# A change to a kernel

A Trainium2 kernel in Tile. Each change is traced through the code before it is run; then its result is given, and at the end why.

## The inputs

From the reference program:

~~~python
D_MODEL = 1024
BATCH = 1
SEQ = 512
DEPTH = 1
GRID_W = 64
CTX_LEN = 256
N_ADA = 9
FFN_HIDDEN = 2816
D_HYENA = 512
HYENA_N_PROJ = 3
SHORT_CONV_W = 3
FILTER_EMB_BANDS = 16
FILTER_EMB_DIM = 1 + 2 * FILTER_EMB_BANDS
FILTER_HIDDEN = 64
FILTER_INNER = 2
FILTER_OUT_SCALE = 0.02 * FILTER_HIDDEN ** -0.5
DECAY_TARGET = 1e-2
FAST_DECAY_PCT = 0.3
SLOW_DECAY_PCT = 1.5
N_DIFF_HEADS = 4
DIFF_HEAD_DIM = 64
D_DIFF = N_DIFF_HEADS * 2 * DIFF_HEAD_DIM
D_MIX = D_HYENA + D_DIFF
D_IN = HYENA_N_PROJ * D_HYENA + 3 * D_DIFF
ROPE_BASE = 10000.0
Q_BLOCK = 128
RMS_EPS = 1e-6
SUBLN_EPS = 1e-5
kernel_name = 'hybrid_hyena_diffattn_dit_layer'
_drawn_inputs = setup_inputs
def setup_inputs(seed: int = 0) -> dict:
    key = jax.random.key(seed)
    ks = jax.random.split(key, 24)
    def nrm(k, shape, s):
        return s * jax.random.normal(k, shape, jnp.float32)
    return {
        'x': nrm(ks[0], (BATCH, SEQ, D_MODEL), 1.0),
        'c': nrm(ks[1], (BATCH, D_MODEL), 1.0),
        'ctx': nrm(ks[2], (BATCH, CTX_LEN, D_MODEL), 1.0),
        'c_ctx': nrm(ks[3], (D_MODEL,), 1.0),
        'ada_w': nrm(ks[4], (DEPTH, D_MODEL, N_ADA * D_MODEL), 0.5 * D_MODEL ** -0.5),
        'ada_b': nrm(ks[5], (DEPTH, N_ADA * D_MODEL), 0.01),
        'norm_g': 1.0 + nrm(ks[6], (DEPTH, 3, D_MODEL), 0.02),
        'ffn_w_gate': nrm(ks[7], (DEPTH, 2, D_MODEL, FFN_HIDDEN), D_MODEL ** -0.5),
        'ffn_w_up': nrm(ks[8], (DEPTH, 2, D_MODEL, FFN_HIDDEN), D_MODEL ** -0.5),
        'ffn_w_down': nrm(ks[9], (DEPTH, 2, FFN_HIDDEN, D_MODEL), FFN_HIDDEN ** -0.5),
        'w_in': nrm(ks[10], (DEPTH, D_MODEL, D_IN), D_MODEL ** -0.5),
        'w_out': nrm(ks[11], (DEPTH, D_MIX, D_MODEL), D_MIX ** -0.5),
        'hyena_conv_w': nrm(ks[12], (DEPTH, SHORT_CONV_W, HYENA_N_PROJ * D_HYENA), SHORT_CONV_W ** -0.5),
        'hyena_conv_b': nrm(ks[13], (DEPTH, HYENA_N_PROJ * D_HYENA), 0.01),
        'filt_w1': nrm(ks[14], (DEPTH, FILTER_EMB_DIM, FILTER_HIDDEN), FILTER_EMB_DIM ** -0.5),
        'filt_b1': nrm(ks[15], (DEPTH, FILTER_HIDDEN), 0.1),
        'filt_w_inner': nrm(ks[16], (DEPTH, FILTER_INNER, FILTER_HIDDEN, FILTER_HIDDEN), FILTER_HIDDEN ** -0.5),
        'filt_b_inner': nrm(ks[17], (DEPTH, FILTER_INNER, FILTER_HIDDEN), 0.1),
        'filt_sin_freq': 1.0 + nrm(ks[18], (DEPTH, FILTER_HIDDEN), 0.02),
        'filt_w_out': nrm(ks[19], (DEPTH, FILTER_HIDDEN, 2 * D_HYENA), FILTER_OUT_SCALE),
        'hyena_bias': nrm(ks[20], (DEPTH, D_HYENA), 1.0),
        'diff_lambda': nrm(ks[21], (DEPTH, 4, DIFF_HEAD_DIM), 0.1),
        'diff_subln_g': 1.0 + nrm(ks[22], (DEPTH, 2 * DIFF_HEAD_DIM), 0.02),
        'final_g': 1.0 + nrm(ks[23], (D_MODEL,), 0.02),
    }
def setup_inputs(seed=0):
    import zlib
    import numpy as np
    out = dict(_drawn_inputs(seed))
    spreads = {}
    factors = {'ada_b': 3.94,
     'norm_g': 5.761,
     'hyena_conv_b': 8.0,
     'filt_w1': 2.822,
     'filt_b1': 8.0,
     'filt_b_inner': 8.0,
     'filt_sin_freq': 8.0,
     'filt_w_out': 2.951,
     'diff_subln_g': 64.0,
     'final_g': 8.087,
     'diff_lambda': 8.0}
    for name, (base, spread) in spreads.items():
        noise = np.random.default_rng([zlib.crc32(name.encode()), seed]).standard_normal(out[name].shape)
        drawn = base * np.exp(spread * noise) if base else spread * noise
        out[name] = __import__('jax').numpy.asarray(drawn.astype(out[name].dtype))
    for name, factor in factors.items():
        out[name] = (out[name] * factor).astype(out[name].dtype)
    return out
~~~

## The kernel

This version passes the check below. Parts that the changes do not touch are left out, as marked.

~~~python
import math
import numpy as np
import concourse.bass as bass
import concourse.tile as tile
from concourse import mybir
from concourse.masks import make_identity
from concourse._compat import with_exitstack
from contextlib import ExitStack
F32 = mybir.dt.float32
F32R = mybir.dt.float32r
AF = mybir.ActivationFunctionType
ALU = mybir.AluOpType
AX = mybir.AxisListType
PSUM = bass.MemoryType.PSUM
P = 128
D = 1024
KT = D // P
TL = 512
TC = 256
TT = TL + TC
FF = 2816
# ... lines 22 to 28 stand in the diff
DH = 512
HC = 256
NL = 512
HEADS = 4
EPS = 1e-6
SUB_EPS = 1e-5
LAM_INIT = 0.8 - 0.6 * math.exp(0.0)
ARENA_R, ARENA_R2, ARENA_F = 28672, 8192, 18496
GAP = 64
R2_AT = ARENA_R + GAP
# ... lines 39 to 47 left out
Gv Z G G Z G Z Z Z G Z Z Z G Cg I0 Dg I0 I1 T0 T0 I1 S0 Cg Dgv T0 C S0 C Cg C X0 S0 T1 T1 S1g X0 S0 T1 Y0 Q0
# ... lines 49 to 64 left out
class Arena:
# ... lines 66 to 70 left out
    def extend(self, ap, at, words):
        self.parts.append((at, at + words, ap))
        self.free = sorted(self.free + [(at, at + words, 0)])
    def view(self, a, b):
# ... lines 75 to 77 left out
        raise MemoryError("block across parts")
    def get(self, words, at=None):
        words = (words + 7) // 8 * 8
        small = words < SMALL and self.zone > 0
        best = None
        segs = self.free
        runs = []
        for s, e, t in segs:
            if runs and runs[-1][-1][1] == s:
                runs[-1].append((s, e, t))
            else:
                runs.append([(s, e, t)])
        for run in runs:
            lo, hi = run[0][0], run[-1][1]
            if hi - lo < words:
                continue
            for start in (lo, hi - words):
                t = max(tt for s, e, tt in run if s < start + words and e > start)
                inside = start >= self.words - self.zone and self.zone > 0
                key = (small != inside, hi - lo != words, t)
                if best is None or key < best[0]:
                    best = (key, start)
        if at is not None:
            cover = sum(max(0, min(e, at + words) - max(s, at)) for s, e, _ in segs)
            best = (None, at) if cover == words else None
        if best is None:
            raise MemoryError(f"arena: no {words} words in {segs}")
        a, b = best[1], best[1] + words
        rest = []
        for s, e, t in segs:
            if e <= a or s >= b:
                rest.append((s, e, t))
                continue
            if s < a:
                rest.append((s, a, t))
            if e > b:
                rest.append((b, e, t))
        self.free = sorted(rest)
        self.low = min(self.low, sum(e - s for s, e, _ in self.free))
        return Block(self, a, b)
    def put(self, *blocks):
        for b in blocks:
            ar = b.arena
            ar.clock += 1
            ar.free = sorted(ar.free + [(b.a, b.b, ar.clock)])
# ... lines 123 to 125 left out
    def v(self, *dims):
        n = math.prod(dims)
        assert n <= self.b - self.a
        ap = self.arena.view(self.a, self.a + n)
        if len(dims) == 1:
            return ap
        names = "abcde"[:len(dims)]
        kw = {x: d for x, d in zip(names[1:], dims[1:])}
        return ap.rearrange(f"p ({' '.join(names)}) -> p {' '.join(names)}", **kw)
class Ring:
    def __init__(self, arena, n, words):
        self.blocks = [arena.get(words) for _ in range(n)]
        self.i = 0
    def next(self):
        self.i += 1
        return self.blocks[(self.i - 1) % len(self.blocks)]
@with_exitstack
def dit_layer(ctx: ExitStack, tc: tile.TileContext, a, out):
    nc = tc.nc
# ... lines 145 to 155 stand in the diff
        s = PC[name][0] + i
        return prm[:, s:s + n]
    ident = const.tile([P, P], F32, name="ident")
    make_identity(nc, ident)
    ones_d = const.tile([P, P], F32, name="ones_d")
    V.memset(ones_d, 1.0 / D)
    ones_e = const.tile([P, P], F32, name="ones_e")
    V.memset(ones_e, 1.0 / P)
    eps_t = const.tile([P, 2], F32, name="eps_t")
    V.memset(eps_t[:, 0:1], EPS)
# ... lines 166 to 173 left out
    A = Arena(const.tile([P, ARENA_F], F32, name="arena_f"), ARENA_F, ZONE_F)
    R = Arena(const.tile([P, ARENA_R], F32R, name="arena_r"), ARENA_R)
    sL_b, sC_b = A.get(KT * TL), A.get(KT * TC)
    sL, sC = sL_b.v(KT, TL), sC_b.v(KT, TC)
    def s_seg(seg):
        t0, n, st = seg
        return sL[:, :, t0:t0 + n] if st == 0 else sC[:, :, t0 - TL:t0 - TL + n]
    r_raw, r_h, r_l = Ring(A, 2, 2048), Ring(R, 3, 1024), Ring(R, 3, 1024)
    aux = {"lo": V, "ew": G}
    def take(parts, word):
        name = word.rstrip("gvp")
        aux["plain"] = "p" in word[len(name):]
        aux["lo"], aux["ew"] = G if "g" in word[len(name):] else V, V if "v" in word[len(name):] else G
        next(parts[name])
        aux["lo"], aux["ew"] = V, G
    def split(hi, lo, src, eng=V):
        S.copy(hi, src)
        eng.tensor_tensor(out=lo, in0=src, in1=hi.bitcast(F32), op=ALU.subtract)
    def stream(src, width=1024):
        raw = r_raw.next()
        nc.sync.dma_start(raw.v(2 * width), src)
        res = []
        for c in range(2):
            h, l = r_h.next().v(width), r_l.next().v(width)
            split(h, l, raw.v(2, width)[:, c, :], aux["lo"])
            res.append((h, l))
        return res
    def mm3(out_, lh, ll, rh, rl, start, stop):
        T.matmul(out_, lh, rh, start=start, stop=False)
        T.matmul(out_, lh, rl, start=False, stop=False)
        T.matmul(out_, ll, rh, start=False, stop=stop)
    def finish_mods(j, st, src):
        s0 = PC["ada_b"][0] + 8 * j
        V.tensor_tensor(out=mod[:, st, j, :], in0=src, in1=prm[:, s0:s0 + 8], op=ALU.add)
        if j % 3 == 1:
            n = j // 3
            V.scalar_tensor_tensor(out=gsc[:, st, n, :], in0=mod[:, st, j, :], scalar=1.0,
                                   in1=pc("g", 8 * n, 8), op0=ALU.add, op1=ALU.mult)
        if j in (2, 8):
            V.tensor_scalar(out=hg[:, st, j // 8, :], in0=mod[:, st, j, :], scalar1=0.5, scalar2=None, op0=ALU.mult)
    def first_mods(ring, slots, rows):
        banks = []
        def products():
            for i in range(KT):
                t = bank1(f"ada_a{i}")
                banks.append(t)
                for c in range(2):
                    h, l = slots[c]
                    w = ring.next().v(1024)
# ... lines 223 to 226 left out
                    else:
                        split(h, l, w, aux["lo"])
                    for k in range(4):
                        for vec, x in terms:
                            T.matmul(t[0:4, 0:256], vec[:, 4 * c + k, :], x[:, 256 * k:256 * k + 256],
                                     start=c + k == 0 and x is terms[0][1], stop=c + k == 4 and x is terms[-1][1])
                    yield
        def places():
            for i in range(KT):
                t = banks[i]
                row, red_b = rows.next().v(256)[0:4], A.get(8)
                red = red_b.v(2, 4)[:, :, 0:2]
                S.copy(row, t[0:4, 0:256])
                for j in range(2):
                    T.transpose(t[:, 256 + 4 * j:260 + 4 * j], row[:, P * j:P * j + P], ident[0:4, 0:4])
                V.tensor_reduce(out=red, in_=t[:, 256:264].rearrange("p (j h s) -> p j s h", j=2, h=2),
                                axis=AX.X, op=ALU.add)
                for j in range(2):
                    V.tensor_scalar(out=mod[:, :, j, i], in0=red[:, j, :], scalar1=pc("ada_b", 8 * j + i),
                                    scalar2=None, op0=ALU.add)
                V.tensor_scalar(out=gsc[:, :, 0, i], in0=mod[:, :, 1, i], scalar1=1.0, scalar2=pc("g", i),
                                op0=ALU.add, op1=ALU.mult)
                A.put(red_b)
                yield
        return products(), places()
# ... lines 252 to 270 stand in the diff
                for st in streams:
                    acc, sc = acc_b[st].v(D), cs[:, k, st:st + 1]
                    if k == 0:
# ... lines 274 to 285 stand in the diff
        e = eps_t[:, eps_col:eps_col + 1]
        S.activation(r, mean_ps, AF.Abs_reciprocal_sqrt, bias=e)
        V.scalar_tensor_tensor(out=t, in0=mean_ps, scalar=e, in1=r, op0=ALU.add, op1=ALU.mult)
        V.scalar_tensor_tensor(out=t, in0=t, scalar=-0.5, in1=r, op0=ALU.mult, op1=ALU.mult)
        V.scalar_tensor_tensor(out=r, in0=t, scalar=1.5, in1=r, op0=ALU.add, op1=ALU.mult)
        tmp.put(tb)
        return rb
    def rms_sum(seg, n_add=KT, tmp=A, eng=V):
        s, n = s_seg(seg), seg[1]
        acc_b, sq = tmp.get(n), [tmp.get(n) for _ in range(2)]
        S.activation(acc_b.v(n), s[:, 0, :], AF.Square)
        for k in range(1, KT):
            S.activation(sq[k % 2].v(n), s[:, k, :], AF.Square)
            if k < n_add:
                eng.tensor_tensor(out=acc_b.v(n), in0=acc_b.v(n), in1=sq[k % 2].v(n), op=ALU.add)
        return [acc_b] + (sq if n_add == KT else [sq[(KT - 1) % 2], sq[KT % 2]]), n_add
    def rms_rinv(seg, name, blocks, n_add, tmp=A):
        n = seg[1]
        m = bank1(f"ms_{name}")[:, :n]
        left = KT - n_add
        for i, b in enumerate(blocks[:1 + left]):
            T.matmul(m, ones_d, b.v(n), start=i == 0, stop=i == left)
        A.put(*blocks)
        return rinv_of(m, 0, n, tmp)
    def modulate(seg, nidx, uh, ul, k, y, rb):
        t0, n, st = seg
        sc, sh = gsc[:, st, nidx, k:k + 1], mod[:, st, 3 * nidx, k:k + 1]
        hi, lo = uh[:, k, t0:t0 + n], ul[:, k, t0:t0 + n]
        V.scalar_tensor_tensor(out=y, in0=s_seg(seg)[:, k, :], scalar=sc, in1=rb.v(n), op0=ALU.mult, op1=ALU.mult)
        S.activation(hi, y, AF.Identity, bias=sh)
        if aux["lo"] is V:
            V.scalar_tensor_tensor(out=lo, in0=y, scalar=sh, in1=hi.bitcast(F32), op0=ALU.add, op1=ALU.subtract)
        else:
            G.tensor_scalar(out=y, in0=y, scalar1=1.0, scalar2=sh, op0=ALU.mult, op1=ALU.add)
            G.tensor_tensor(out=lo, in0=y, in1=hi.bitcast(F32), op=ALU.subtract)
    def adaln(seg, nidx, u, name):
        n = seg[1]
        sums = rms_sum(seg)
        yield
        rb = rms_rinv(seg, name, *sums)
        yield
        ys = Ring(A, 3, n)
        for k in range(KT):
            y = ys.next().v(n)
            modulate(seg, nidx, *u(), k, y, rb)
            if k == KT - 1:
                A.put(rb, *ys.blocks)
# ... lines 333 to 350 left out
    def combine(t, lo, hi):
        eb = A.get(2 * HC)
        e = eb.v(2 * HC)
        S.copy(e, t[0])
        V.tensor_tensor(out=lo, in0=t[1], in1=e, op=ALU.add)
        V.tensor_tensor(out=hi, in0=e, in1=t[1], op=ALU.subtract)
        A.put(eb)
    flt = {}
    def filter_mlp():
        half = NL // 2
        flt["w"], h_b, h2_b = A.get(2 * DH), A.get(NL), A.get(half)
        tmp_b = [A.get(half) for _ in range(2)] + [A.get(3 * P)]
# ... lines 363 to 368 left out
        for i in range(3):
            z = bank1(f"flt_z{i}")[:, :half]
            T.matmul(z, ws[:, i, :], h, start=True, stop=True)
# ... lines 372 to 378 left out
            if i < 2:
                S.activation(h, x, AF.Sin)
            else:
                for j in range(2):
                    S.activation(h_b.v(2, half)[:64, j, :], x[64 * j:64 * j + 64], AF.Sin)
# ... lines 384 to 386 left out
    def filter_spectrum():
        m_b = [[R.get(1024, A_AT + 4096 + (2 * i + j) * 1024) for j in range(2)] for i in range(2)]
        fw = [[b.v(1024) for b in x] for x in m_b]
        raw = r_raw.blocks[1]
        nc.sync.dma_start(raw.v(2048), a["dft"][0])
        for i in range(2):
            split(fw[i][0], fw[i][1], raw.v(2, 1024)[:, i, :])
# ... lines 394 to 396 left out
        dec_r, hd_r, t_r, sp_r = Ring(A, 2, HC), Ring(A, 2, 2 * HC), Ring(A, 2, HC), Ring(A, 1, 4 * HC)
        for half in range(2):
            for lt in range(4):
                dec = dec_r.next().v(HC)
                nc.gpsimd.dma_start(dec, a["decay"][half, lt])
                hd = hd_r.next().v(2, HC)
                hp = bank1(f"flt_o{half}{lt}").rearrange("p (d c) -> p d c", d=2)
                T.matmul(hp, h[:, lt * P:(lt + 1) * P], wo[:, half], start=True, stop=True)
# ... lines 405 to 408 left out
                for i, op in enumerate((ALU.add, ALU.subtract)):
                    t = t_r.next().v(HC)
                    aux["ew"].tensor_tensor(out=t, in0=hd[:, 0, :], in1=hd[:, 1, :], op=op)
                    split(s_b[i][0].v(4, HC)[:, lt, :], s_b[i][1].v(4, HC)[:, lt, :], t)
                if half and lt == 3:
                    A.put(flt["h"], flt["w"], *dec_r.blocks, *hd_r.blocks, *t_r.blocks)
                yield
            for ft in range(2):
                t = dft_fwd(fw, lambda par, trig, m: [b.v(4, HC)[:, 2 * par + m, :] for b in s_b[trig]],
                            ft, [bank1(f"dft_k{half}{ft}{i}") for i in range(2)])
                sp_b = sp_r.next()
# ... lines 420 to 422 left out
                if half and ft:
                    A.put(*sp_r.blocks, *s_b[0], *s_b[1], *m_b[0], *m_b[1])
                yield
    def ffn(idx, n_tok, segs, tail_segs, u_b, uh, ul, places, wd_at, side, before_last, first):
        act_b = Ring(A, 2, n_tok)
        f0 = 0
        for g, nf in enumerate(GROUPS):
            last = g == len(GROUPS) - 1
            ah_b, al_b = [R.get(nf * n_tok, x) for x in places(g, nf)]
            ah, al = ah_b.v(nf, n_tok), al_b.v(nf, n_tok)
            for fi in range(nf):
                if f0 + fi < N_FIRST:
                    for _ in first:
                        pass
                    split(ah[:, fi, :], al[:, fi, :], late["act"].v(N_FIRST, n_tok)[:, fi, :])
# ... lines 438 to 441 left out
                t = bank2(f"gu{idx}{g}{fi}")
                pg, pu = t[:, 0:n_tok], t[:, 512:512 + n_tok]
                for m, pp in enumerate((pg, pu)):
                    wh, wl = [w.rearrange("p (k f) -> p k f", k=KT) for w in wgt[m]]
                    for t0, n, _ in segs:
                        for k in range(KT):
                            mm3(pp[:, t0:t0 + n], wh[:, k, :], wl[:, k, :],
                                uh[:, k, t0:t0 + n], ul[:, k, t0:t0 + n], k == 0, k == KT - 1)
                act = act_b.next().v(n_tok)
                S.activation(act, pg, AF.Silu)
                V.tensor_tensor(out=act, in0=pu, in1=act, op=ALU.mult)
                split(ah[:, fi, :], al[:, fi, :], act)
                side(f0 + fi)
            if last:
                A.put(*act_b.blocks)
            def down(i, wh, wl, d, seg):
                t0, n, st = seg
                t = bank1(f"dn{idx}{g}{i}{d}")[:, :n]
                for f in range(nf):
                    mm3(t, wh[:, f, :], wl[:, f, :], ah[:, f, t0:t0 + n], al[:, f, t0:t0 + n], f == 0, f == nf - 1)
                dst = s_seg(seg)[:, d, :]
                V.scalar_tensor_tensor(out=dst, in0=t, scalar=hg[:, st, idx, d:d + 1], in1=dst,
                                       op0=ALU.mult, op1=ALU.add)
            wsrc = [a["wd"][(f0 * P * D + dp * nf * P * 256):(f0 * P * D + (dp + 1) * nf * P * 256)]
                    .rearrange("(p x) -> p x", p=P) for dp in range(4)]
            if not last:
                for dp in range(4):
                    wgt = stream(wsrc[dp], nf * P)
                    for d2 in range(2):
                        wh, wl = [w.rearrange("p (f d) -> p f d", f=nf) for w in wgt[d2]]
                        d = 2 * dp + d2
                        for i, seg in enumerate(segs):
                            down(i, wh, wl, d, seg)
                A.put(ah_b, al_b)
            else:
                A.put(*u_b)
                wd_b = [R.get(nf * D, wd_at + i * nf * D) for i in range(2)]
                wdh, wdl = [b.v(4, 2, nf, P) for b in wd_b]
                for dp in range(4):
                    raw = r_raw.next()
                    nc.sync.dma_start(raw.v(2 * nf * P), wsrc[dp])
                    split(wdh[:, dp], wdl[:, dp], raw.v(2, nf, P))
                after = before_last()
                for i, seg in enumerate(tail_segs):
                    for d in range(KT):
                        if i and d == 0:
                            yield
                        down(i, wdh[:, d // 2, d % 2], wdl[:, d // 2, d % 2], d, seg)
# ... lines 490 to 494 left out
            f0 += nf
    def macaron1(u_b, uh, ul, pre, act_b, side, steps):
        NP0 = GROUPS1[0]
        x_b = [R.get(1024, A_AT + 12 * 2 * HT), R.get(1024, R2_AT + 6144), R.get(1024, R2_AT + 7168)]
        slots = [(b.v(2, 512)[:, 0, :], b.v(2, 512)[:, 1, :])
                 for b in x_b + r_h.blocks[::-1] + r_l.blocks[::-1]]
        NS = len(slots)
        ab = R.get(2 * 4 * TT, R2_AT)
        acts = {}
        def act_views(nf):
            return [ab.v(2, 4, TT)[:, i, 0:nf, :] for i in range(2)]
        acts[0] = act_views(NP0)
        ah, al = acts[0]
        for f in range(NP0):
            if f == 0:
                pg, pu = [t[:, :TT] for t in pre]
            else:
                wgt = stream(a["wgu0"][f])
                pg, pu = bank2(f"g0{f}")[:, :TT], bank2(f"u0{f}")[:, :TT]
                for m, pp in enumerate((pg, pu)):
                    wh, wl = [w.rearrange("p (k f) -> p k f", k=KT) for w in wgt[m]]
                    for t0, n, _ in (SEG_L, SEG_C):
# ... lines 517 to 527 stand in the diff
        b11, b12, b21, b22 = blk(0, 0), blk(0, 1), blk(1, 0), blk(1, 1)
# ... lines 529 to 561 stand in the diff
        for g, nf in enumerate(GROUPS1):
            last = g == len(GROUPS1) - 1
            if g:
                for pr in range(nf // 2):
                    for m in range(2):
                        units.append(a["wgu1"][(f0 - NP0) // 2 + pr, m])
                        order += [("p", (g, pr, m, j), len(units) - 1) for j in range(7)]
            n_d = min(KT, 2048 // (nf * P))
            for d in range(KT):
                if d % n_d == 0:
                    at = f0 * P * D + d * nf * P * P
                    units.append(a["wd1"][at:at + n_d * nf * P * P].rearrange("(p x) -> p x", p=P))
                order.append(("d", (g, nf, d, d % n_d), len(units) - 1))
            f0 += nf
        raws = {}
        def load(u):
            if u < len(units):
                raws[u] = r_raw.next()
                nc.sync.dma_start(raws[u].v(2048)[:, :units[u].shape[1]], units[u])
        s_r = [A.get(512) for _ in range(2)]
        sv = [b.v(512) for b in s_r]
        def source(i):
            kind, arg, u = order[i]
            if kind == "d":
                g, nf, d, dd = arg
                return raws[u].v(2048)[:, dd * nf * P:(dd + 1) * nf * P], []
            a11, a12, a21, a22 = [raws[u].v(4, 512)[:, k, :] for k in range(4)]
            j = arg[3]
            src = (a11, sv[1], a21, sv[0], a12, a22, sv[1])[j]
            sums = {1: [(sv[0], a21, a22, ALU.add), (sv[1], sv[0], a11, ALU.subtract)],
                    2: [(a21, a11, a21, ALU.subtract)], 6: [(sv[1], a12, sv[1], ALU.subtract)]}.get(j, [])
            return src, sums
# ... lines 594 to 597 left out
        def cast(i):
            u = order[i][2]
            if i == 0 or order[i - 1][2] != u:
                load(u + 1)
            src = source(i)[0]
            S.copy(slots[i % NS][0][:, :src.shape[1]], src)
        def low(i):
            src = source(i)[0]
            h, l = [w[:, :src.shape[1]] for w in slots[i % NS]]
            V.tensor_tensor(out=l, in0=src, in1=h.bitcast(F32), op=ALU.subtract)
# ... lines 608 to 616 stand in the diff
                terms = ((wh, bh), (wh, bl), (wl, bh))
# ... lines 618 to 668 stand in the diff
            for f in fs:
                mm3(t, wh[:, f, :], wl[:, f, :], ah[:, f, t0:t0 + n], al[:, f, t0:t0 + n], f == fs[0], f == fs[-1])
            return t
        def after_down(t, d, seg):
            dst = s_seg(seg)[:, d, :]
            V.scalar_tensor_tensor(out=dst, in0=t, scalar=hg[:, seg[2], 0, d:d + 1], in1=dst, op0=ALU.mult, op1=ALU.add)
        LA = NS - 1
        load(0)
        for i in range(LA):
# ... lines 678 to 690 stand in the diff
            if kind == "p":
# ... lines 692 to 728 stand in the diff
    SEG_L, SEG_C = (0, TL, 0), (TL, TC, 1)
    SEG_A, SEG_B = (0, TL // 2, 0), (TL // 2, TL // 2, 0)
    S.activation(cs.rearrange("p k s -> p s k"), pc("c", 0, 16).rearrange("p (s k) -> p s k", s=2), AF.Silu)
    split(cs4[:, :, 0:2], cs4[:, :, 2:4], cs)
    S.copy(cs0[:, :, 0:2], cs)
# ... lines 734 to 740 stand in the diff
        spare = r_raw.blocks[1]
        ada_ring.blocks += [Block(A, spare.a + i * 1024, spare.a + (i + 1) * 1024) for i in range(2)]
        y_r = [Ring(E, 2, TL), Ring(E, 2, TC)]
        slots = [(r_h.blocks[2].v(1024), r_l.blocks[2].v(1024)), [b.v(KT * TT)[:, KT * TT - 1024:] for b in u_b]]
        first = {}
        def load_x():
            for i in range(2):
                nc.sync.dma_start(sL[:, 4 * i:4 * i + 4, :], a["xT"][:, 4 * i:4 * i + 4, :])
                yield
            nc.sync.dma_start(sC, a["ctxT"])
            yield
        def first_norm(i):
            seg = (SEG_L, SEG_C)[i]
            sums = rms_sum(seg, tmp=E, eng=aux["ew"])
            yield
            rb = rms_rinv(seg, f"a{i}", *sums, tmp=E)
            yield
            for k in range(KT):
                y = y_r[i].next().v(seg[1])
# ... lines 760 to 764 left out
        def first_tile(i):
            t0, n, _ = (SEG_L, SEG_C)[i]
            for k in range(KT):
                for m in range(2):
                    if m not in first:
                        first[m] = bank2(f"gu0{m}")
                    wh, wl = first["w"][m]
                    mm3(first[m][:, t0:t0 + n], wh[:, k, :], wl[:, k, :], uh[:, k, t0:t0 + n], ul[:, k, t0:t0 + n],
                        k == 0, k == KT - 1)
                yield
        prods, places = first_mods(ada_ring, slots, rows)
        parts = {"x": load_x(), "A": prods, "M": places, "P": filter_mlp(), "R0": first_norm(0), "R1": first_norm(1),
                 "E": first_weights(), "f0": first_tile(0), "f1": first_tile(1), "B": spec}
        for word in START.split():
            take(parts, word)
        for name, g in parts.items():
            assert name == "B" or next(g, 0) == 0, name
    R.extend(ctx.enter_context(tc.tile_pool(name="late", bufs=1)).tile([P, ARENA_R2], F32R, name="arena_r2"),
             R2_AT, ARENA_R2)
    steps = ada_steps(ADA)
    def side(f):
        for _ in range(SIDE[f] if f < len(SIDE) else 0):
# ... lines 787 to 793 stand in the diff
    u_b = [R.get(KT * TT, U_AT + i * KT * TT) for i in range(2)]
    uh, ul = u_b[0].v(KT, TT), u_b[1].v(KT, TT)
    def proj(pp, h, l, t0, n):
        h, l = [w.rearrange("p (k f) -> p k f", k=KT) for w in (h, l)]
        for k in range(KT):
            mm3(pp, h[:, k, :], l[:, k, :], uh[:, k, t0:t0 + n], ul[:, k, t0:t0 + n], k == 0, k == KT - 1)
    yhy_d = dram.tile([4, P, TL], F32, name="yhy_d")
    def hy_tile(i, wgt, dst):
        t = bank1(f"hy_ps{i}")
        proj(t, wgt[0], wgt[1], 0, TL)
        w0 = PC["conv_w"][0]
        S.activation(dst, t, AF.Identity, scale=prm[:, w0 + 12 + i:w0 + 13 + i], bias=pc("conv_b", i))
        V.scalar_tensor_tensor(out=dst[:, 1:], in0=t[:, :TL - 1], scalar=prm[:, w0 + i:w0 + i + 1],
                               in1=dst[:, 1:], op0=ALU.mult, op1=ALU.add)
        V.scalar_tensor_tensor(out=dst[:, :TL - 1], in0=t[:, 1:], scalar=prm[:, w0 + 24 + i:w0 + 25 + i],
                               in1=dst[:, :TL - 1], op0=ALU.mult, op1=ALU.add)
    dft_b = {}
    def dft_load():
        for n, at in (("e", A_AT), ("o", A_AT + 4096), ("t", A_AT + 6144)):
            dft_b[n] = [R.get(1024, at), R.get(1024, at + 1024)]
        raw = r_raw.next()
        nc.sync.dma_start(raw.v(2048), a["dft"][0])
        for i, n in enumerate("eo"):
            split(dft_b[n][0].v(1024), dft_b[n][1].v(1024), raw.v(2, 1024)[:, i, :], aux["lo"])
        yield
        raw = r_raw.next()
        nc.sync.dma_start(raw.v(2048)[:, 0:1024], a["dft"][1][:, 0:1024])
        split(dft_b["t"][0].v(1024), dft_b["t"][1].v(1024), raw.v(2048)[:, 0:1024], aux["lo"])
        yield
    hy = {0: {}, 1: {}}
    def hy_in(half):
# ... lines 825 to 827 left out
        for c2 in range(2):
            ct = 2 * half + c2
            x_b = [A.get(TL) for _ in range(2)]
# ... lines 831 to 837 left out
    def hy_fwd(half):
# ... lines 839 to 842 left out
        for e in range(2):
            t = bank1(f"ut{half}{e}")
            for lt in range(2):
                for c2 in range(2):
                    T.transpose(t[:, lt * HC + c2 * P:lt * HC + (c2 + 1) * P],
                                uc[:, c2, e, lt * P:(lt + 1) * P], ident)
            split(ut_b[0].v(2, 2 * HC)[:, e], ut_b[1].v(2, 2 * HC)[:, e], t)
        yield
        h["t"] = []
        for ft in range(2):
            fw = [[b.v(1024) for b in dft_b[n]] for n in "eo"]
            t = bank2(f"dft_u{half}{ft}")
# ... lines 855 to 859 left out
    def hy_spec(half):
# ... lines 861 to 863 left out
        for ft in range(2):
            k_b, u_b2 = [A.get(4 * HC) for _ in range(2)]
# ... lines 866 to 872 left out
            for i in range(2):
# ... lines 874 to 876 left out
                V.tensor_tensor(out=us[:, i, 0, :], in0=tm[:, 0, 0, :], in1=tm[:, 0, 1, :], op=ALU.subtract)
# ... lines 878 to 880 left out
            V.tensor_tensor(out=gf[:, 1, :], in0=yf[:, 0, :], in1=yf[:, 1, :], op=ALU.subtract)
            split(gh[:, ft], gl[:, ft], gf, aux["lo"])
# ... lines 883 to 892 left out
    def hy_out(half):
# ... lines 894 to 897 left out
        for c2 in range(2):
# ... lines 899 to 901 left out
            t = bank1(f"y_ps{ct}").rearrange("p (e m) -> p e m", e=2)
# ... lines 903 to 925 left out
    def rotated(t, x):
# ... lines 927 to 929 left out
        S.copy(raw, t)
        V.tensor_tensor(out=x, in0=t, in1=rope[:, 0, :], op=ALU.mult)
        V.stream_shuffle(sw, raw, mask)
        aux["ew"].tensor_tensor(out=sw, in0=sw, in1=rope[:, 1, :], op=ALU.mult)
        V.tensor_tensor(out=x, in0=x, in1=sw, op=ALU.add)
        A.put(raw_b, sw_b)
    def qk(hd):
# ... lines 937 to 940 left out
        t = bank1(f"q_ps{hd}")
# ... lines 942 to 945 left out
        heads[hd].append(A.get(TT))
        k = heads[hd][1].v(TT)
        t, tc_ = bank1(f"k_ps{hd}"), bank1(f"kc_ps{hd}")[:, :TC]
# ... lines 949 to 951 left out
        S.copy(k[:, TL:], tc_)
        yield
    def values(c):
# ... lines 955 to 958 left out
        for t2 in range(3):
            t = bank1(f"v_ps{c}{t2}").rearrange("p (a f) -> p a f", a=2)
# ... lines 961 to 965 left out
            split(vh[:, 2 * t2:2 * t2 + 2, :], vl[:, 2 * t2:2 * t2 + 2, :], t)
            yield
    def stack_qk(hd):
        q, k = heads[hd][0].v(TL), heads[hd][1].v(TT)
        stk[hd] = [R.get(2048, STK_AT[hd] + 2048 * s) for s in range(2)]
        for s in range(2):
            b = stk[hd][s].v(2048)
            qt, k1, k2 = b[:, 0:TL], b[:, TL:TL + TT], b[:, TL + TT:]
            r, o = slice(64 * s, 64 * s + 64), slice(64 - 64 * s, 128 - 64 * s)
            S.copy(qt[r], q[r])
            V.tensor_tensor(out=qt[o], in0=q[r], in1=qt[r].bitcast(F32), op=ALU.subtract)
            S.copy(k1[r], k[r])
            V.tensor_tensor(out=k2[r], in0=k[r], in1=k1[r].bitcast(F32), op=ALU.subtract)
# ... lines 979 to 983 left out
    def lam_prep():
# ... lines 985 to 988 left out
        V.tensor_tensor(out=lp, in0=lam_in[:, :, 0, :], in1=lam_in[:, :, 1, :], op=ALU.mult)
        V.tensor_reduce(out=l8[:, 0:2], in_=lp, axis=AX.X, op=ALU.add)
        S.activation(l8[:, 2:4], l8[:, 0:2], AF.Exp)
        late["nlam"] = l8[:, 4:5]
        V.scalar_tensor_tensor(out=late["nlam"], in0=l8[:, 3:4], scalar=-LAM_INIT, in1=l8[:, 2:3],
                               op0=ALU.add, op1=ALU.subtract)
        late["p"] = [Ring(A, 4, TT), Ring(A, 2, TT)]
        late["a"] = [R.get(1024, R2_AT + 6144 + 1024 * i) for i in range(2)]
        late["z"] = Ring(A, 4, 8)
        yield
    pr, zs = {}, {}
    def scores(hd, qt):
        z = zs[hd, qt] = late["z"].next().v(8)
        pr[hd, qt] = []
        for s in range(2):
            b = stk[hd][s].v(2048)
            qs, kh, kl = b[:, qt * P:(qt + 1) * P], b[:, TL:TL + TT], b[:, TL + TT:]
            sc = bank2(f"sc{hd}{qt}{s}")
            for b in range(2):
                o = sc[:, 512 * b:512 * b + 384]
                T.matmul(o, qs, kh[:, 384 * b:384 * b + 384], start=True, stop=False)
                T.matmul(o, qs, kl[:, 384 * b:384 * b + 384], start=False, stop=True)
            scv = sc.rearrange("p (b w) -> p b w", b=2)[:, :, :384]
            V.tensor_reduce(out=z[:, 4 + s:5 + s], in_=scv, axis=AX.XY, op=ALU.max)
            V.tensor_scalar(out=z[:, 6 + s:7 + s], in0=z[:, 4 + s:5 + s], scalar1=-scale, scalar2=None,
                            op0=ALU.mult)
            pt = late["p"][s].next()
            S.activation(pt.v(2, 384), scv, AF.Exp, scale=scale, bias=z[:, 6 + s:7 + s],
                         accum_out=z[:, s:s + 1])
            pr[hd, qt].append(pt.v(TT))
# ... lines 1019 to 1021 left out
    def weights(hd, qt):
        z, (p0, p1) = zs[hd, qt], pr[hd, qt]
        V.reciprocal(z[:, 2:4], z[:, 0:2])
        V.tensor_tensor(out=z[:, 3:4], in0=z[:, 3:4], in1=late["nlam"], op=ALU.mult)
# ... lines 1026 to 1032 left out
    def attend(hd, half):
        vh, vl = [b.v(6, 256) for b in v_b[hd // 2]]
        e = slice((hd % 2) * P, (hd % 2 + 1) * P)
        t = bank1(f"o_ps{hd}{half}")[:, :256]
        for g in range(3):
            tr = bank1(f"tr{hd}{half}{g}")
            for kt in range(2):
                for q in range(2):
                    T.transpose(tr[:, kt * 256 + q * P:kt * 256 + (q + 1) * P],
                                pr[hd, 2 * half + q][0][:, (2 * g + kt) * P:(2 * g + kt + 1) * P], ident)
            b = late["a"][0]
            late["a"].reverse()
            ah, al = b.v(2, 512)[:, 0, :], b.v(2, 512)[:, 1, :]
            split(ah, al, tr)
            for kt in range(2):
                k = 2 * g + kt
                mm3(t, vh[:, k, e], vl[:, k, e], ah[:, kt * 256:kt * 256 + 256], al[:, kt * 256:kt * 256 + 256],
                    k == 0, k == 5)
            if g == 2:
                o_b[hd, half] = A.get(256)
                S.copy(o_b[hd, half].v(256), t)
# ... lines 1054 to 1057 left out
    def head_norm(hd, half):
        if half not in yat:
# ... lines 1060 to 1064 left out
        S.activation(sq, o, AF.Square)
        m = bank1(f"om{hd}{half}")[:, :256]
        T.matmul(m, ones_e, sq, start=True, stop=True)
# ... lines 1068 to 1070 left out
        V.tensor_tensor(out=sq, in0=rb.v(256), in1=o, op=ALU.mult)
        aux["ew"].tensor_scalar(out=sq, in0=sq, scalar1=pc("subg"), scalar2=1.0 - LAM_INIT, op0=ALU.mult, op1=ALU.mult)
        split(yh[:, hd, :], yl[:, hd, :], sq, aux["lo"])
# ... lines 1074 to 1077 left out
        V.scalar_tensor_tensor(out=dst, in0=t, scalar=mod[:, 0, 5, d:d + 1], in1=dst, op0=ALU.mult, op1=ALU.add)
    def yhy_load():
        late["yhy"] = [R.get(4 * TL, A_AT + 4096 + i * 4 * TL) for i in range(2)]
        yhy_h, yhy_l = [b.v(4, TL) for b in late["yhy"]]
        for c in range(2):
            raw = r_raw.next()
            for ct in range(2):
                nc.sync.dma_start(raw.v(4, TL)[:, ct, :], yhy_d[2 * c + ct])
            split(yhy_h[:, 2 * c:2 * c + 2, :], yhy_l[:, 2 * c:2 * c + 2, :], raw.v(4, TL)[:, 0:2, :], aux["lo"])
        late["users"] = 2
        yield
    def wo(group, half):
        seg = (SEG_A, SEG_B)[half]
# ... lines 1091 to 1094 left out
        for rw in range(2):
            res = stream(a["wout"][group, rw])
            for c, wgt in enumerate(res):
                wh, wl = [w.rearrange("p (d k f) -> p d k f", d=2, k=4) for w in wgt]
                for d2 in range(2):
                    d = 4 * rw + 2 * c + d2
                    t = bank1(f"wo{group}{half}{d}")[:, :256]
# ... lines 1102 to 1118 left out
        for t0, n, _ in (SEG_A, SEG_B):
# ... lines 1120 to 1133 left out
        for i, _ in enumerate(adaln(SEG_C, 1, lambda: (uh, ul), "b1")):
# ... lines 1135 to 1164 left out
    steps = ada_steps(range(8, 9))
    def before1():
        def after(i):
# ... lines 1168 to 1170 left out
            sums = rms_sum(seg, KT - i)
# ... lines 1172 to 1187 left out
    for _ in ffn(1, TL, [SEG_L], [SEG_A, SEG_B], u_b, uh, ul,
                 lambda g, nf: (A_AT, A_AT + nf * TL), R2_AT, lambda f: [next(steps, None) for _ in range(4)], before1, parts["F"]):
# ... lines 1190 to 1219 left out
        ax, half, j = d // 32, (d % 32) // 16, d % 16
# ... lines 1221 to 1228 left out
    def put(name, v):
        prm[:v.shape[0], PC[name][0]:PC[name][1]] = v
# ... lines 1231 to 1255 left out
        for nf in groups:
# ... lines 1257 to 1287 left out
~~~

## The check

Each version is built for the chip and then run in the instruction-level simulator with its race detector on. The run must end, and the outputs must be finite and agree with the reference within bounds. A version can fail by a data race, a semaphore race, a deadlock, NaN or inf, wrong values, a read of memory that it has not written, or a refusal by the build. The simulator fills memory that was never written with NaN and refuses most reads of bytes that still belong to an earlier tile. Tile gives a tile its slot at its first write; tiles of one tag take their slots in the order in which the code first writes them, while other ready work may be reordered; a deadlock over slots is found when the kernel is built. The race detector takes semaphore waits and drains, with what follows from them, as order. Queue order serves between TensorE's matmuls and transposes, except in the row-tile case below; on another engine it does not order a compute instruction's write after an earlier compute instruction's read, whatever the distance. It also counts as data races, when nothing orders them, two engines on one PSUM bank and 32-partition quadrant, reads included; two matmuls from different row tiles of one tiling mode into one bank and quadrant; and two Pool instructions in which different Q7 cores both read or both write the same 16 partitions, the cores being counted from each operand's start partition. A wait on an engine's compute instruction covers its earlier compute instructions. Most reads of SBUF or PSUM bytes last written under another tensor's name are refused, padding included.

## Change 1, to the kernel above

~~~diff
--- before.py
+++ after.py
@@ -22,7 +22,7 @@
 NFT = FF // P
 GROUPS = (5, 6, 7, 4)
 GROUPS1 = (4, 2, 4, 4, 4, 4)
-PACE = {"p": 0.2, 2: 0.35, 4: 1.6}
+PACE = {"p": (0, .15, .2, .25, .3, .45), "d": (0, .4, 1.4, 1.5, 1.7, 0)}
 HT = TT // 2
 ADA = range(2, 8)
 N_FIRST = 2
@@ -145,11 +145,18 @@
     V, S, G, T = nc.vector, nc.scalar, nc.gpsimd, nc.tensor
     const = ctx.enter_context(tc.tile_pool(name="const", bufs=1))
     dram = ctx.enter_context(tc.tile_pool(name="dram", bufs=1, space=bass.MemoryType.DRAM))
-    ps = ctx.enter_context(tc.tile_pool(name="ps", bufs=1, space=PSUM))
+    banks = {"n": (2, 4)}
+    def new_banks(name, *n):
+        if "ctx" in banks:
+            banks["ctx"].close()
+        banks["ctx"], banks["n"] = ExitStack(), n
+        banks["ps"] = banks["ctx"].enter_context(tc.tile_pool(name=name, bufs=1, space=PSUM))
+    ctx.callback(lambda: banks["ctx"].close())
+    new_banks("ps0", 2, 4)
     def bank2(name):
-        return ps.tile([P, 1024], F32, tag="two", name=name, bufs=2)
+        return banks["ps"].tile([P, 1024], F32, tag="two", name=name, bufs=banks["n"][0])
     def bank1(name):
-        return ps.tile([P, 512], F32, tag="one", name=name, bufs=4)
+        return banks["ps"].tile([P, 512], F32, tag="one", name=name, bufs=banks["n"][1])
     prm = const.tile([P, NPC], F32, name="prm")
     nc.sync.dma_start(prm, a["prm"])
     def pc(name, i=0, n=1):
@@ -252,19 +259,17 @@
     def ada_sum(j, st, acc):
         red_b = A.get(KT)
         red = red_b.v(KT)
-        for half in range(2):
-            pt = bank1(f"ada_ps{j}_{st}{half}")
-            for n in range(4):
-                T.transpose(pt[:, n * P:(n + 1) * P], acc[:, (4 * half + n) * P:(4 * half + n + 1) * P], ident)
-            V.tensor_reduce(out=red[:, 4 * half:4 * half + 4], in_=pt.rearrange("p (n k) -> p n k", k=P),
-                            axis=AX.X, op=ALU.add)
+        pt = bank2(f"ada_ps{j}_{st}")
+        for n in range(KT):
+            T.transpose(pt[:, n * P:(n + 1) * P], acc[:, n * P:(n + 1) * P], ident)
+        V.tensor_reduce(out=red, in_=pt.rearrange("p (n k) -> p n k", k=P), axis=AX.X, op=ALU.add)
         finish_mods(j, st, red)
         A.put(red_b)
     def ada_steps(js):
-        ring = Ring(A, 2, D)
+        ring, accs = Ring(A, 2, D), Ring(A, 2 if js[0] < 5 else 1, D)
         for j in js:
             streams = (0, 1) if j < 5 else (0,)
-            acc_b = [A.get(D) for _ in streams]
+            acc_b = [accs.next() for _ in streams]
             for k in range(KT):
                 w = ring.next().v(D)
                 nc.sync.dma_start(w, a["ada"][j - 2, :, k, :])
@@ -274,12 +279,11 @@
                         V.tensor_scalar(out=acc, in0=w, scalar1=sc, scalar2=None, op0=ALU.mult)
                     else:
                         V.scalar_tensor_tensor(out=acc, in0=w, scalar=sc, in1=acc, op0=ALU.mult, op1=ALU.add)
-                    yield
+                    yield "sum" if k == KT - 1 and st == streams[-1] else ""
             for st in streams:
                 ada_sum(j, st, acc_b[st].v(D))
-                A.put(acc_b[st])
-                yield
-        A.put(*ring.blocks)
+                yield "" if st == streams[-1] else "sum"
+        A.put(*ring.blocks, *accs.blocks)
     def rinv_of(mean_ps, eps_col, n, tmp=A):
         rb, tb = tmp.get(n), tmp.get(n)
         r, t = rb.v(n), tb.v(n)
@@ -517,11 +521,12 @@
                         for k in range(KT):
                             mm3(pp[:, t0:t0 + n], wh[:, k, :], wl[:, k, :],
                                 uh[:, k, t0:t0 + n], ul[:, k, t0:t0 + n], k == 0, k == KT - 1)
-            act = act_b.next().v(TT)
+            act = act_b.v(2, TT)[:, f % 2, :]
             S.activation(act, pg, AF.Silu)
             V.tensor_tensor(out=act, in0=pu, in1=act, op=ALU.mult)
             split(ah[:, f, :], al[:, f, :], act)
             side(f)
+        new_banks("ps1", 4, 0)
         t_b = [[R.get(4 * HT, A_AT + (2 * i + j) * 4 * HT) for j in range(2)] for i in range(3)]
         def blk(kh, th):
             return [w[:, 4 * kh:4 * kh + 4, HT * th:HT * th + HT] for w in (uh, ul)]
@@ -529,33 +534,34 @@
         t1, t2, t3 = [[b.v(4, HT) for b in x] for x in t_b]
         t4 = b12
         def token_sums():
-            z_ = A.get(2 * HT)
-            x, y, z = [b.v(2, HT) for b in act_b.blocks + [z_]]
-            def sub(eng, o, p, q, op=ALU.subtract):
+            x, z = act_b.v(4, HT)[:, 0:2, :], act_b.v(4, HT)[:, 2:4, :]
+            def sub(o, p, q, op=ALU.subtract):
                 p, q = [w.bitcast(F32) if w.dtype == F32R else w for w in (p, q)]
-                eng.tensor_tensor(out=o, in0=p, in1=q, op=op)
+                V.tensor_tensor(out=o, in0=p, in1=q, op=op)
+            y_ = A.get(2 * HT)
+            y = y_.v(2, HT)
             for q in range(2):
                 c = slice(2 * q, 2 * q + 2)
                 p11, p12, p21, p22 = [[w[:, c, :] for w in b] for b in (b11, b12, b21, b22)]
-                sub(G, z, p12[1], p11[1])
-                sub(V, x, p12[0], p11[0])
-                sub(G, y, p22[0], p12[0])
-                sub(V, x, x, z, ALU.add)
+                sub(x, p12[0], p11[0])
+                sub(z, p12[1], p11[1])
+                sub(x, x, z, ALU.add)
                 split(t1[0][:, c, :], t1[1][:, c, :], x)
                 yield
-                sub(G, z, p22[1], p12[1])
-                sub(V, x, p22[0], x)
-                sub(V, x, x, p22[1], ALU.add)
+                sub(x, p22[0], x)
+                sub(x, x, p22[1], ALU.add)
                 split(t2[0][:, c, :], t2[1][:, c, :], x)
                 yield
-                sub(V, y, y, z, ALU.add)
-                split(t3[0][:, c, :], t3[1][:, c, :], y)
+                sub(z, p22[0], p12[0])
+                sub(y, p22[1], p12[1])
+                sub(z, z, y, ALU.add)
+                split(t3[0][:, c, :], t3[1][:, c, :], z)
+                yield
+                sub(x, p21[0], x)
+                sub(x, x, p21[1], ALU.add)
+                split(t4[0][:, c, :], t4[1][:, c, :], x)
                 if q:
-                    A.put(z_)
-                yield
-                sub(V, x, p21[0], x)
-                sub(V, x, x, p21[1], ALU.add)
-                split(t4[0][:, c, :], t4[1][:, c, :], x)
+                    A.put(y_)
                 yield
         units, order = [], []
         f0, done = 0, 0
@@ -608,9 +614,9 @@
         st = {}
         def product(g, pr, m, j, slot):
             if j == 0:
-                st["ab"], st["cd"] = bank2(f"ab{g}{pr}{m}"), bank2(f"cd{g}{pr}{m}")
-            at = (0, 1, 2, 3, 0, 2, 3)[j]
-            o = st["cd" if at > 1 else "ab"][:, 512 * (at % 2):512 * (at % 2) + HT]
+                st["ab"], st["dc"] = bank2(f"ab{g}{pr}{m}"), bank2(f"dc{g}{pr}{m}")
+            at = (0, 1, 3, 2, 0, 3, 2)[j]
+            o = st["dc" if at > 1 else "ab"][:, 512 * (at % 2):512 * (at % 2) + HT]
             bh, bl = (b11, t2, t3, t1, b21, t4, b22)[j]
             wh, wl = [w.rearrange("p (k f) -> p k f", k=4) for w in slot]
             for k in range(4):
@@ -618,51 +624,42 @@
                 for n, (w, b) in enumerate(terms):
                     T.matmul(o, w[:, k, :], b[:, k, :], start=j < 4 and k + n == 0, stop=k == 3 and n == 2,
                              skip_group_check=True)
-        def after_product(g, pr, m, j, banks):
-            pa, pb, pc_, pd = [banks[i // 2][:, 512 * (i % 2):512 * (i % 2) + HT] for i in range(4)]
-            act = [b.v(2, HT) for b in act_b.blocks]
+        def after_product(g, pr, m, j, ab, dc):
+            pa, pb, pd, pc_ = [x[:, 512 * i:512 * i + HT] for x in (ab, dc) for i in range(2)]
+            act = act_b.v(4, HT)
             ah, al = acts[g]
-            def out(i, t, src=None):
-                o = act[i][:, t, :]
+            def out(o, src):
                 if m == 0:
-                    S.activation(o, o if src is None else src, AF.Silu)
+                    S.activation(o, src, AF.Silu)
                 else:
                     V.tensor_tensor(out=o, in0=src, in1=o, op=ALU.mult)
-            def add(i, t, p, q):
-                if m == 0:
-                    V.tensor_tensor(out=act[i][:, t, :], in0=p, in1=q, op=ALU.add)
-                    out(i, t)
-                else:
-                    w = st["w_r"].next().v(HT)
-                    V.tensor_tensor(out=w, in0=p, in1=q, op=ALU.add)
-                    out(i, t, w)
             if "u_r" not in st:
-                st["u_r"], st["w_r"] = Ring(A, 2, HT), Ring(A, 2, HT)
-            u_r, w_r = st["u_r"], st["w_r"]
+                st["u_r"], st["w"] = Ring(A, 2, HT), A.get(2 * HT)
+            w = st["w"].v(2, HT)
             if j == 0:
-                st["u"] = u_r.next().v(HT)
+                st["u"] = st["u_r"].next().v(HT)
                 S.copy(st["u"], pa)
             elif j == 1:
                 V.tensor_tensor(out=st["u"], in0=pb, in1=st["u"], op=ALU.add)
             elif j == 2:
-                st["w"] = act[1][:, 1, :] if m == 0 else w_r.next().v(HT)
-                V.tensor_tensor(out=st["w"], in0=pc_, in1=st["u"], op=ALU.add)
+                st["c22"] = w[:, 0, :] if m else act[:, 3, :]
+                V.tensor_tensor(out=st["c22"], in0=pc_, in1=st["u"], op=ALU.add)
             elif j == 3:
-                V.tensor_tensor(out=st["w"], in0=pd, in1=st["w"], op=ALU.add)
-                out(1, 1, st["w"])
+                V.tensor_tensor(out=st["c22"], in0=pd, in1=st["c22"], op=ALU.add)
+                out(act[:, 3, :], st["c22"])
             elif j == 4:
-                out(0, 0, pa)
-            elif j == 5:
-                add(1, 0, pc_, st["u"])
+                out(act[:, 0, :], pa)
+            elif j == 6:
+                o = w if m else act[:, 1:3, :]
+                V.tensor_tensor(out=o, in0=dc.rearrange("p (b w) -> p b w", b=2)[:, :, :HT],
+                                in1=st["u"].unsqueeze(1).to_broadcast([P, 2, HT]), op=ALU.add)
+                out(act[:, 1:3, :], o)
                 if m:
-                    split(ah[:, 2 * pr + 1, :], al[:, 2 * pr + 1, :], act_b.blocks[1].v(TT))
-            else:
-                add(0, 1, pd, st["u"])
-                if m:
-                    split(ah[:, 2 * pr, :], al[:, 2 * pr, :], act_b.blocks[0].v(TT))
-        def down(g, nf, d, slot, seg):
+                    for i in range(2):
+                        split(ah[:, 2 * pr + i, :], al[:, 2 * pr + i, :], act_b.v(2, TT)[:, i, :])
+        def down(g, nf, d, slot, seg, bank):
             t0, n, strm = seg
-            t = bank1(f"dn0{g}{d}{strm}")[:, :n]
+            t = bank[:, t0:t0 + n]
             ah, al = acts[g]
             wh, wl = [w[:, :nf * P].rearrange("p (f d) -> p f d", f=nf) for w in slot]
             fs = [f for i in range(nf // 2) for f in (2 * i + 1, 2 * i)] if g else range(nf)
@@ -678,13 +675,14 @@
             sums_of(i)
             cast(i)
             low(i)
-        sums, paced = token_sums(), [0.0]
+        sums, paced = token_sums(), [0.0, ""]
         pending, n = None, len(order)
-        def pace(share):
+        def pace(share, sums):
             paced[0] += share
-            while paced[0] >= 1:
+            while paced[0] >= 1 and (sums or paced[1] != "sum"):
                 paced[0] -= 1
-                next(steps, None)
+                paced[1] = next(steps, "")
+                sums = False
         for i, (kind, arg, u) in enumerate(order):
             last = kind == "d" and arg[0] == len(GROUPS1) - 1
             slot = slots[i % NS]
@@ -692,37 +690,39 @@
                 if arg[3] == 0:
                     acts[arg[0]] = act_views(GROUPS1[arg[0]])
                 product(*arg, slot)
-                post = lambda arg=arg, banks=(st["ab"], st["cd"]): after_product(*arg, banks)
+                post = lambda arg=arg, ab=st["ab"], dc=st["dc"]: after_product(*arg, ab, dc)
             else:
                 g, nf, d, _ = arg
                 if pending and d == 0:
                     pending()
                     pending = None
-                ts = [(down(g, nf, d, slot, seg), d, seg) for seg in ((SEG_L,) if last else (SEG_L, SEG_C))]
+                bank = bank2(f"dn{g}{d}")
+                ts = [(down(g, nf, d, slot, seg, bank), d, seg) for seg in ((SEG_L,) if last else (SEG_L, SEG_C))]
                 post = lambda ts=ts: [after_down(*x) for x in ts]
+            if pending:
+                pending()
             ahead = i + LA
             if ahead < n:
                 cast(ahead)
                 sums_of(ahead + 1)
-            if pending:
-                pending()
-            if ahead < n:
                 low(ahead)
             pending = post
             if kind == "d" and arg[0] == 0:
                 next(sums, None)
             elif not last:
-                pace(PACE["p" if kind == "p" else arg[1]])
+                pace(PACE[kind][arg[0]], kind == "d" or arg[3] in (2, 5))
         pending()
-        for _ in steps:
-            raise ValueError("modulations left")
+        left = sum(1 for _ in steps)
+        if left:
+            raise ValueError(f"{left} modulation steps left")
         assert next(sums, 0) == 0
-        A.put(*st["u_r"].blocks, *st["w_r"].blocks, *s_r, *act_b.blocks)
+        A.put(*st["u_r"].blocks, st["w"], *s_r, act_b)
         R.put(*u_b, *[b for x in t_b for b in x])
+        new_banks("ps2", 2, 4)
         yield
         for i in range(n - KT, n):
             g, nf, d, _ = order[i][1]
-            after_down(down(g, nf, d, slots[i % NS], SEG_C), d, SEG_C)
+            after_down(down(g, nf, d, slots[i % NS], SEG_C, bank2(f"dnc{d}")), d, SEG_C)
             if d == KT - 1:
                 R.put(ab, *x_b)
             yield
@@ -734,7 +734,7 @@
     u_b = [R.get(KT * TT, U_AT + i * KT * TT) for i in range(2)]
     uh, ul = u_b[0].v(KT, TT), u_b[1].v(KT, TT)
     spec = filter_spectrum()
-    act_b = Ring(A, 2, TT)
+    act_b = A.get(2 * TT)
     with tc.tile_pool(name="early", bufs=1) as early:
         E = Arena(early.tile([P, ARENA_R2], F32, name="arena_e"), ARENA_R2)
         ada_ring, rows = Ring(E, 3, 1024), Ring(E, 1, 256)
@@ -787,7 +787,7 @@
             next(spec)
         if f == len(SIDE) - 1:
             assert next(spec, 0) == 0
-        for _ in range((2, 6, 6, 4)[f]):
+        for _ in range((3, 6, 6, 3)[f]):
             next(steps)
     rest = macaron1(u_b, uh, ul, [first[m] for m in range(2)], act_b, side, steps)
     next(rest)
~~~

### Trace

1. The hunks, in order.
   - `PACE` becomes per-kind tuples indexed by group.
   - The PSUM pool becomes replaceable: `ps0` (2 two-bank, 4 one-bank slots), then `ps1` (4, 0), then `ps2` (2, 4).
   - `ada_sum` uses one `bank2` tile; `ada_steps` keeps its accumulators in a ring and yields "sum" marks.
   - `act_b` becomes one 1536-word block; `token_sums` moves to VectorE with new scratch.
   - `product` swaps the second tile's halves ("dc"); `after_product` joins two adds into one.
   - `down` takes a bank from its caller; the loop puts `pending()` before `cast`; `side` takes (3, 6, 6, 3) steps.

2. PSUM space. `ps0` is 2·2+4 = 8 banks, `ps1` 4·2 = 8, `ps2` 8. The Trainium skill's PSUM page gives 8 banks of 2 KiB per partition, so each pool fills PSUM exactly, and each needs the earlier one closed. `new_banks` calls `banks["ctx"].close()` before entering the next pool. The pool `late` is opened between `ps0` and its close, but it is an SBUF pool, so the PSUM order is still last in, first out. The exit callback closes whichever pool remains.

3. Does anything request a one-bank tile while that count is 0? Between `new_banks("ps1", 4, 0)` and `new_banks("ps2", 2, 4)` only `macaron1` runs, with `steps`. `ada_sum` now calls `bank2`, `down` receives `bank2`, and `product` uses `bank2`. The filter spectrum is finished in `side` by `assert next(spec, 0) == 0`, and the first yield follows `ps2`. No one-bank request falls in the window.

4. Steps. For j = 2, 3, 4 there are 16+2 yields each, for j = 5, 6, 7 there are 8+1: 54+27 = 81. `side` takes 3+6+6+3 = 18, exactly j = 2, so `hg` for the first down products is written beforehand. 63 remain. The paces are:
   - g1: 14·.15 + 8·.4 = 5.3
   - g2: 5.6+11.2 = 16.8
   - g3: 7+12 = 19
   - g4: 8.4+13.6 = 22
   - g5: 12.6

   The total is 75.7. About 63.1 is reached at the end of g4; a step held by the mark is kept as backlog in `paced[0]`, and g5 supplies 12.6 more. `left` should be 0. The `next` in `pace` that follows the last yield, in g5, runs the final `A.put`.

5. Slots of tag "two" in `ps1`. In a unit, ab is first written at j=0, dc at j=2; a modulation tile may come after j=2 and another after j=5. The next ab at j=0 comes before the old dc's last reader, which is `post` of j=6, issued in that same trip. Is there a cycle? Old ab's last reader is `post` of j=4, issued in the trip of j=5. The tiles possibly unreleased are dc and two modulation tiles, three in all, and the new ab takes the fourth slot. The new dc comes after the old dc's reader. At the down products, d=0 calls `pending()` before taking its bank; later ones hold two. Every wait points to earlier code, so no cycle forms. In `ps0` the first `ada_ps2_` tile comes after both readers of `g03`, `u03`, so two slots suffice.

6. Halves of dc. `at = (0, 1, 3, 2, 0, 3, 2)[j]`: j=2 and j=5 write dc columns 512..895, j=3 and j=6 write 0..383. `pa, pb, pd, pc_` unpacks as ab0, ab1, dc0, dc1, so `pc_` holds j=2 and j=5 and `pd` holds j=3 and j=6. `start=j < 4 and k + n == 0` clears each of four banks once; the Trainium skill's PSUM page limits that clearing to the bank and quadrants written, so ab0's start does not touch dc. j=4, 5, 6 accumulate onto their own bank's earlier sum. Does j=5 add to dc1 before `post` of j=2 read it? That post is issued in trip 3, and the dependency orders the later write.

7. The joined add. At j=6 the input is dc as [P,2,384], with `u` broadcast to the same shape. Its result goes to indices 1 and 2 of `act_b.v(4, HT)`: index 1 is feature 0, second half = pd+u; index 2 is feature 1, first half = pc+u. These match the removed `add(0, 1, pd, ...)` and `add(1, 0, pc_, ...)`. Only one tensor input lies in PSUM, and the skill's one-PSUM-input limit for VectorE is kept. Index 3 is c22, index 0 is pa. For m=1, `w[:, 0, :]` serves c22 at j=2 and j=3 and is overwritten at j=6 after its reader, within one tracked tile. The splits read `act_b.v(2, TT)[:, i, :]`, all four quarters written.

8. `token_sums`. t1 = (p12−p11) high plus low; t2 = p22 high − x + p22 low; t3 uses z and y, leaving x as t2; t4 = p21 − x + p21 low. t4 overwrites the c slice of b12 only after t3 read it. There are four yields per q, eight in all, matching eight g0 downs; `A.put(y_)` comes before the last yield. z is rewritten for t3 after its t1 use. Correct.

9. Moved `pending()`. The order cast, sums, low is kept, and `post` touches no weight slot or raw block. Slot (i+8) % 9 belonged to product i−1, already issued. `ada_steps` with one stream takes alternate ring blocks, each rewritten at k=0. The reduction over [P,8,128] spans two banks that eight transposes filled.

10. `down` writes columns 0..511 and 512..767, one bank each. The tail after the yield uses `SEG_C` in `ps2`, columns 512..767, and the same slots as before.

11. Arena A in words: sL 4096, sC 2048, `r_raw` 4096, `act_b` 1536, step ring 2048, accumulators 2048, `s_r` 1024, `u_r` 768, `w` 768: 18432 of 18496, leaving 64 words for the 8-word `red_b`. The removed version had the same peak (four 384-word blocks, two accumulators). Differences are contiguity: `act_b` needs 1536 and `w` 768 in one piece, and the accumulators are still held when `s_r` and `y_` are taken. Placement depends on the left-out `ZONE_F`, on lines 384-386 and on START, so fragmentation cannot be formed here. `y_` itself needed and freed a 768-word piece.

12. Forecast. No ordering or value fault was found. The riskiest new access is the two-bank read of dc at j=6; it is closed by the `at` table with the unpacking and by the one-PSUM-input rule. The remaining exposure is a build refusal from the arena's tight fit. A pass is expected.

Verdict before the run: it passes the check (chance of passing: 77 in 100).

### Result

The version passed the check.

## Why change 1 passed

A near version read memory that it had not written, or went out of bounds:

~~~text
RuntimeError: Attempt to read data for sbuf tensor hg_83 (id: 16) accessed memory that's uninitialized
~~~

From that version to this one:

~~~diff
--- before.py
+++ after.py
@@ -267,8 +267,8 @@
         A.put(red_b)
     def ada_steps(js):
-        ring = Ring(A, 2, D)
+        ring, accs = Ring(A, 2, D), Ring(A, 2 if js[0] < 5 else 1, D)
         for j in js:
             streams = (0, 1) if j < 5 else (0,)
-            acc_b = [A.get(D) for _ in streams]
+            acc_b = [accs.next() for _ in streams]
             for k in range(KT):
                 w = ring.next().v(D)
@@ -280,10 +280,9 @@
                     else:
                         V.scalar_tensor_tensor(out=acc, in0=w, scalar=sc, in1=acc, op0=ALU.mult, op1=ALU.add)
-                    yield ""
+                    yield "sum" if k == KT - 1 and st == streams[-1] else ""
             for st in streams:
-                yield "sum"
                 ada_sum(j, st, acc_b[st].v(D))
-                A.put(acc_b[st])
-        A.put(*ring.blocks)
+                yield "" if st == streams[-1] else "sum"
+        A.put(*ring.blocks, *accs.blocks)
     def rinv_of(mean_ps, eps_col, n, tmp=A):
         rb, tb = tmp.get(n), tmp.get(n)
~~~

The version holds because `hg` is complete before the first down product. `finish_mods` writes `hg` for j = 2, and `after_down` reads `hg[:, seg[2], 0, d:d+1]` as a scalar. During group 0's downs the loop calls `next(sums, None)` and never `pace`, so only the steps taken in `side` count: `(3, 6, 6, 3)`, 18 in all. For j = 2 the generator yields 16 times in the `k` loop, then once per stream after `ada_sum`. Calls 17 and 18 therefore run `ada_sum` for streams 0 and 1.

The near version yielded `"sum"` before `ada_sum`. Call 17 stopped before stream 0's sum; call 18 ran that sum and stopped before stream 1's. The count of 18 was unchanged, but `hg[:, 1, 0, :]` had no writer before `after_down` for `SEG_C`. The message names `hg_83` as uninitialized; it does not name the reader, so that read is likely the one. `yield "" if st == streams[-1] else "sum"`, placed after the sum, prevents it.

The deciding rule comes from the message and the check: a VectorE read of never-written SBUF memory is refused. Tile orders a read only after writes already issued, and this write was issued later.

On a chip. No chip run of this version is shown, and a pass in the simulator leaves that open.

The trace in hindsight. The forecast was right. Step 4 decided it: 16+2 yields for j = 2 against 3+6+6+3 = 18, with `hg` written beforehand. Step 12 named the two-bank dc read as riskiest instead; the near run broke at the yield position. 

Recounted: 81 yields, 63 left after `side`, paces 75.7 in total and 63.1 by the end of g4; arena 18432 of 18496 words. Step 11 left fragmentation open because `ZONE_F` and other lines are left out; the pass settles that it fits. Step 3 rests on the unprinted length of `SIDE`, and step 2 on the builder accepting the pool order; the pass settles both for the build.

To carry over. When a yield moves across the work in a generator stepped by fixed counts, count which call executes the last write, not only how many yields there are, and compare it with the first reader in issue order.
